# Hybrid network: masked attention, two convolutional FFNs and an mLSTM layer

A Trainium2 kernel in Tile, and a series of changes to it. Each change is traced through the code, then its result is given.

The kernel builds a list of weight parts; each step of the last loop loads and splits part j into F32R high and low halves (`wh`, `wl`), then runs the callbacks in `after` and the matmuls of part j - 2. Matmuls accumulate high and low products in PSUM tiles of tag "acc", and tag "m" serves the small products; scalar and vector evacuate them. Attention queries, keys and probabilities are transposed in 32×32 blocks by vector and put together through a DRAM tile. Activations pass through the single-slot tags hid0 to hid21 and the four-slot tag "tok". Tile derives waits from reads and writes, and a tile's slot is freed when its last access is done.

## The inputs

The reference program's inputs, by name, type and shape:

~~~text
x: float32 [1, 256, 2048]
attn_norm: float32 [1, 2048]
attn_w_qkv: float32 [1, 2048, 6144]
attn_q_gain: float32 [1, 128]
attn_k_gain: float32 [1, 128]
attn_w_o: float32 [1, 2048, 2048]
lstm_norm: float32 [1, 2048]
lstm_w_in: float32 [1, 2048, 6152]
lstm_gate_bias: float32 [1, 8]
lstm_conv_w: float32 [1, 4, 2048]
lstm_conv_b: float32 [1, 2048]
lstm_head_gain: float32 [1, 2048]
lstm_w_out: float32 [1, 2048, 2048]
ffn_norm: float32 [2, 2048]
ffn_w_up: float32 [2, 2048, 11264]
ffn_conv_w: float32 [2, 3, 11264]
ffn_conv_b: float32 [2, 11264]
ffn_w_down: float32 [2, 5632, 2048]
~~~

## The kernel

This version passes the check below.

~~~python
from contextlib import ExitStack
import numpy as np
import concourse.bass as bass
import concourse.tile as tile
from concourse import mybir
from concourse._compat import with_exitstack
F32 = mybir.dt.float32
F32R = mybir.dt.float32r
AF = mybir.ActivationFunctionType
ALU = mybir.AluOpType
AX = mybir.AxisListType
P = 128
S = 256
D = 2048
KT = D // P
NT = S // P
HEADS = 16
GRP = 4
LH = 4
FFN = 5632
FT = FFN // P
HALF = FT // 2
KH = HALF // 2
CUTS = (0, 6, 11, 17, 22)
EPS = 1e-6
NEG = -1e30
def _layout():
    at, n = {}, 0
    for name, w in (
        ("ident", 128), ("ones", 128), ("upper", 128), ("cnt", 384), ("neg", 384),
        ("g_ffn0", 16), ("g_lstm", 16), ("g_ffn1", 16),
        ("qk_gain", 2), ("gate_bias", 8), ("lconv", 16 * 5), ("fconv0", 88 * 4), ("fconv1", 88 * 4),
    ):
        at[name] = (n, n + w)
        n += w
    return at, n
SM, SMW = _layout()
def _constants():
    c = {}
    c["ident"] = np.eye(P, dtype=np.float32)
    c["ones"] = np.ones((P, P), np.float32)
    c["upper"] = np.triu(np.ones((P, P), np.float32))
    t = np.arange(S)[:, None]
    s = np.arange(S)[None, :]
    caus = t >= s
    cnt = (caus & (t - s <= 128)).astype(np.float32) + (caus & ((t - s) % 4 == 0)) + (caus & ((t - s) % 16 == 0))
    cnt = cnt.astype(np.float32)
    c["cnt"] = np.concatenate([cnt[:P, :P], cnt[P:, :]], axis=1)
    c["neg"] = np.where(c["cnt"] > 0, 0.0, NEG).astype(np.float32)
    m = np.where(s.T <= t.T, 0.0, NEG).astype(np.float32)
    negT = np.concatenate([m[:P, :], m[P:, P:]], axis=1)
    sel = np.zeros((P, LH, P), np.float32)
    for h in range(LH):
        sel[h, h, :] = -1.0
    return c, negT, sel.reshape(P, LH * P)
@with_exitstack
def hybrid_kernel(ctx: ExitStack, tc: tile.TileContext, x, small, negT, sel, g_attn, gain, w_qkv, w_o, w_gates, w_qk, w_vo,
                  w_out, w_up, w_down, out):
    nc = tc.nc
    PSUM = bass.MemoryType.PSUM
    const = ctx.enter_context(tc.tile_pool(name="const", bufs=1))
    wpool = ctx.enter_context(tc.tile_pool(name="wpool", bufs=2))
    work = ctx.enter_context(tc.tile_pool(name="work", bufs=2))
    psum = ctx.enter_context(tc.tile_pool(name="psum", bufs=4, space=PSUM))
    dram = ctx.enter_context(tc.tile_pool(name="dram", bufs=2, space=bass.MemoryType.DRAM))
    PART = 1024
    parts = []
    after = {}
    before = {}
    def unit(src, cols, fns):
        hold = {}
        for i, (n, f) in enumerate(zip(cols, fns)):
            parts.append((src, sum(cols), sum(cols[:i]), n, hold, f))
        return len(parts) - 1
    def load_split(in_parts, src, total, lo, n, hold, _):
        if lo == 0:
            hold["w"] = wpool.tile([P, 2048], F32, name="wst", tag="wst", bufs=4)
        if in_parts:
            nc.sync.dma_start(hold["w"][:, lo:lo + n], src[:, lo:lo + n])
        elif lo == 0:
            nc.sync.dma_start(hold["w"][:, :total], src)
        w = hold["w"][:, lo:lo + n]
        wh = wpool.tile([P, PART], F32R, name="wh", tag="wh", bufs=3)
        nc.scalar.activation(wh[:, :n], w, AF.Copy)
        wl = wpool.tile([P, PART], F32R, name="wl", tag="wl", bufs=3)
        nc.vector.tensor_tensor(wl[:, :n], w, wh[:, :n].bitcast(F32), op=ALU.subtract)
        return wh, wl
    def at(j, f):
        after.setdefault(j, []).append(f)
    xall = const.tile([P, KT, S], F32, name="xT")
    xT = [xall[:, k] for k in range(KT)]
    sm = const.tile([P, SMW], F32, name="sm")
    ga = const.tile([P, KT], F32, name="ga")
    def C(name):
        if name == "g_attn":
            return ga
        a, b = SM[name]
        return sm[:, a:b]
    ident = C("ident")
    ones = C("ones")
    def prep(k, gname):
        g = C(gname)[:, k:k + 1]
        xs = work.tile([P, 2 * S], F32R, name=f"xs{k}", tag=f"xs{k}", bufs=1)
        nc.scalar.activation(xs[:, :S], xT[k], AF.Copy, scale=g)
        nc.vector.scalar_tensor_tensor(xs[:, S:], xT[k], g, xs[:, :S].bitcast(F32),
                                       op0=ALU.mult, op1=ALU.subtract)
        return xs
    def square(k, first, sq_acc):
        if first:
            nc.scalar.activation(sq_acc, xT[k], AF.Square)
        else:
            sq = work.tile([P, S], F32, name="sq", tag="sq")
            nc.scalar.activation(sq, xT[k], AF.Square)
            nc.vector.tensor_tensor(sq_acc, sq_acc, sq, op=ALU.add)
    def inv_rms(dst, src, n):
        m = work.tile([P, 16], F32, name="ir", tag="ir")
        k = src.shape[-1]
        nc.vector.tensor_scalar(m[:, :k], src, 1.0 / n, EPS, op0=ALU.mult, op1=ALU.add)
        nc.gpsimd.tensor_tensor(dst, m[:, :k], mhalf[:, :k], op=ALU.pow)
    mhalf = const.tile([P, 16], F32, name="mhalf")
    nc.vector.memset(mhalf, -0.5)
    def col_factor(sq_acc):
        pss = psum.tile([P, 512], F32, name="pss", tag="m")
        for tt in range(NT):
            nc.tensor.matmul(pss[:, 2 * tt:2 * tt + 2], sq_acc[:, tt * P:(tt + 1) * P], ones[:, :2],
                             start=True, stop=True)
        col = work.tile([P, 4], F32, name="rcol", tag="rcol")
        inv_rms(col, pss[:, :4], D)
        st["col"] = col
    def row_factor():
        prow = psum.tile([P, 512], F32, name="prow", tag="m")
        for tt in range(NT):
            dg = work.tile([P, P], F32, name="dg", tag="dg")
            nc.vector.tensor_scalar(dg, ident, st["col"][:, 2 * tt:2 * tt + 1], None, op0=ALU.mult)
            nc.tensor.matmul(prow[:, tt * P:(tt + 1) * P], ones, dg, start=True, stop=True)
        r = work.tile([P, S], F32, name="rrow", tag="rrow", bufs=1)
        nc.scalar.activation(r, prow[:, :S], AF.Copy)
        st["row"] = r
    def mm_t(acc, wh, wl, base, ks, xs, first, last, turn=False):
        n = len(ks)
        def wide():
            for i, k in enumerate(ks):
                nc.tensor.matmul(acc, wh[:, (base + i) * P:(base + i + 1) * P], xs[k],
                                 start=first and i == 0, stop=last and i == n - 1)
        def narrow():
            for i, k in enumerate(ks):
                nc.tensor.matmul(acc[:, :S], wl[:, (base + i) * P:(base + i + 1) * P], xs[k][:, :S],
                                 start=False, stop=False)
        for step in ((narrow, wide) if last or turn else (wide, narrow)):
            step()
    def mm_b(accs, wh, wl, ks, xs, first, last, n=512):
        for xp, w in ((0, wh), (S, wh), (0, wl)):
            for i, k in enumerate(ks):
                for tt in range(NT):
                    nc.tensor.matmul(accs[tt], xs[k][:, xp + tt * P:xp + (tt + 1) * P], w[:, i * n:(i + 1) * n],
                                     start=first and xp == 0 and w is wh and i == 0,
                                     stop=last and w is wl and i == len(ks) - 1)
    def t_unit(src, ks, operand, post, split=None):
        ks = list(ks)
        cut = (len(ks) + 1) // 2
        hold = {}
        def mm(wh, wl, p):
            if p == 0:
                hold["a"] = acc_tile("acct")
            mine = ks[:cut] if p == 0 else ks[cut:]
            base = 0
            if split and split[0] in mine:
                base = mine.index(split[0])
                mm_t(hold["a"], wh, wl, 0, mine[:base], operand(), p == 0, False)
                split[1]()
            mm_t(hold["a"], wh, wl, base, mine[base:], operand(), p == 0 and base == 0, p == 1)
            if p == 1:
                post(hold["a"])
        return unit(src, (cut * P, (len(ks) - cut) * P),
                    [lambda wh, wl, p=p: mm(wh, wl, p) for p in range(2)])
    def acc_tile(name):
        return psum.tile([P, 512], F32, name=name, tag="acc")
    def add_halves(acc, name):
        t = work.tile([P, S], F32, name="ev", tag="ev")
        nc.scalar.activation(t, acc[:, S:], AF.Copy)
        z = work.tile([P, S], F32, name=name, tag="z", bufs=3)
        nc.vector.tensor_tensor(z, acc[:, :S], t, op=ALU.add)
        return z
    def residual(acc, k):
        nc.vector.tensor_tensor(xT[k], acc[:, :S], xT[k], op=ALU.add)
        nc.vector.tensor_tensor(xT[k], acc[:, S:], xT[k], op=ALU.add)
    def turn_blocks(srcs, tag, bufs):
        n = len(srcs)
        m = srcs[0].shape[-1] // P
        run = m * n * 32
        t = work.tile([P, 4, m, n, 32], F32, name="tb", tag=tag, bufs=bufs)
        for u, src in enumerate(srcs):
            nc.vector.transpose(t[:, :, :, u].rearrange("p j m r -> p m j r"),
                                src.rearrange("p (m j r) -> p m j r", m=m, j=4))
        d = dram.tile([4, 32, 4, run], F32, name=f"d{run}", tag=f"d{run}")
        for i in range(4):
            nc.gpsimd.dma_start(d[:, :, i].rearrange("j c x -> c j x"),
                                t[32 * i:32 * (i + 1)].rearrange("p j m n r -> p j (m n r)"))
        return d
    def fetch_blocks(d, dst):
        nc.gpsimd.dma_start(dst, d.rearrange("j c i x -> (j c) (i x)"))
    st = {}
    def start_attn():
        acc = work.tile([P, S], F32, name="sqacc", tag="sqacc", bufs=1)
        st["xs"] = []
        def stage(p):
            if p == 0:
                nc.scalar.dma_start(ga, g_attn)
            if p < 8:
                nc.sync.dma_start(xall[:, 2 * p:2 * p + 2], x[:, 2 * p:2 * p + 2, :])
            if p == 9:
                nc.sync.dma_start(sm, small)
        def operands(p):
            if p < 8:
                st["xs"] += [prep(k, "g_attn") for k in (2 * p, 2 * p + 1)]
            elif p < 12:
                for k in range(4 * p - 32, 4 * p - 28):
                    square(k, k == 0, acc)
        for p in range(12):
            before[p] = lambda p=p: (stage(p), operands(p))
        at(11, lambda: col_factor(acc))
    def b_chunk(src, xs_of, post):
        hold = {}
        def mm(wh, wl, q):
            if q == 0:
                hold["a"] = [acc_tile(f"accb{tt}") for tt in range(NT)]
            mm_b(hold["a"], wh, wl, (2 * q, 2 * q + 1), xs_of(), q == 0, q == 7)
            if q == 7:
                post(hold["a"])
        for q in range(4):
            j = unit(src[q], (1024, 1024), [lambda wh, wl, q=q, i=i: mm(wh, wl, 2 * q + i) for i in range(2)])
        return j
    qkT, PT, SMX = {}, {}, {}
    def qk_post(which, g):
        def post(accs):
            col = st["col"]
            ss = work.tile([P, 8], F32, name="ss", tag="ss")
            junk = work.tile([P, P], F32, name="junk", tag="junk")
            raw = work.tile([P, NT, 512], F32, name="raw", tag="tok", bufs=4)
            for tt in range(NT):
                r = col[:, 2 * tt:2 * tt + 1]
                nc.scalar.activation(raw[:, tt], accs[tt], AF.Copy, scale=r)
                for a in range(GRP):
                    nc.scalar.activation(junk, raw[:, tt, a * P:(a + 1) * P], AF.Square,
                                         accum_out=ss[:, tt * GRP + a:tt * GRP + a + 1])
            f = work.tile([P, 8], F32, name="qf", tag="qf")
            inv_rms(f, ss, P)
            if which == 0:
                nc.vector.tensor_scalar(f, f, float(P) ** -0.5, None, op0=ALU.mult)
            for tt in range(NT):
                for a in range(GRP):
                    z = raw[:, tt, a * P:(a + 1) * P]
                    nc.vector.tensor_scalar(z, z, f[:, tt * GRP + a:tt * GRP + a + 1], None, op0=ALU.mult)
            st["raw", which, g] = raw
        return post
    def qk_turn(which, g):
        raw = st.pop(("raw", which, g))
        d = turn_blocks([raw[:, tt] for tt in range(NT)], "tok", 4)
        t = work.tile([P, 1024], F32, name="td", tag="tok", bufs=4)
        fetch_blocks(d, t)
        st["td", which, g] = t
    def qk_take(which, g):
        v = st.pop(("td", which, g)).rearrange("p (i m r) -> p m i r", i=4, r=32)
        for a in range(0, GRP, 2):
            slot = ((0, 1, 20), (2, 3, 21))[which][(g * 2 + a // 2) % 3]
            t = work.tile([P, 512], F32, name=f"qkT{which}", tag=f"hid{slot}", bufs=1)
            nc.scalar.activation(t.rearrange("p (m i r) -> p m i r", m=4, i=4), v[:, 2 * a:2 * a + 4], AF.Copy,
                                 scale=C("qk_gain")[:, which:which + 1])
            for b in range(2):
                qkT[which, g * GRP + a + b] = t[:, b * S:(b + 1) * S]
    def scores(h):
        q, k = qkT.pop((0, h)), qkT.pop((1, h))
        ps = psum.tile([P, 512], F32, name="psc", tag="m")
        nc.tensor.matmul(ps[:, :P], q[:, :P], k[:, :P], start=True, stop=True)
        nc.tensor.matmul(ps[:, P:3 * P], q[:, P:], k, start=True, stop=True)
        sc = work.tile([P, 384], F32, name="sc", tag="z", bufs=3)
        nc.vector.tensor_tensor(sc, ps[:, :384], C("neg"), op=ALU.add)
        mx = work.tile([P, 4], F32, name="mx", tag="mx")
        den = work.tile([P, 4], F32, name="den", tag="den")
        e = work.tile([P, 384], F32, name="e", tag="y", bufs=3)
        p = work.tile([P, 384], F32, name="p", tag="sg", bufs=4)
        for tt, sl in ((0, slice(0, P)), (1, slice(P, 3 * P))):
            nc.vector.tensor_reduce(mx[:, tt:tt + 1], sc[:, sl], axis=AX.X, op=ALU.max)
        nc.vector.tensor_scalar(mx[:, 2:4], mx[:, 0:2], -1.0, None, op0=ALU.mult)
        for tt, sl in ((0, slice(0, P)), (1, slice(P, 3 * P))):
            nc.scalar.activation(e[:, sl], sc[:, sl], AF.Exp, bias=mx[:, 2 + tt:3 + tt])
            nc.vector.scalar_tensor_tensor(p[:, sl], e[:, sl], 1.0, C("cnt")[:, sl], op0=ALU.mult,
                                           op1=ALU.mult, accum_out=den[:, tt:tt + 1])
        nc.vector.reciprocal(den[:, 2:4], den[:, 0:2])
        for tt, sl in ((0, slice(0, P)), (1, slice(P, 3 * P))):
            nc.vector.tensor_scalar(p[:, sl], p[:, sl], den[:, 2 + tt:3 + tt], None, op0=ALU.mult)
        SMX[h] = p
    def p_turn(h):
        d = turn_blocks([SMX.pop(h)], "y", 3)
        t = work.tile([P, 384], F32, name=f"PT{h}", tag=f"hid{h + 4}", bufs=1)
        fetch_blocks(d, t)
        PT[h] = t.rearrange("p (i b r) -> p b i r", i=4, r=32)
    def v_post(g):
        def post(accs):
            v = work.tile([P, NT, 512], F32, name="vsb", tag="tok", bufs=4)
            for tt in range(NT):
                r = st["col"][:, 2 * tt:2 * tt + 1]
                if tt == 0:
                    nc.scalar.activation(v[:, tt], accs[tt], AF.Copy, scale=r)
                else:
                    nc.vector.tensor_scalar(v[:, tt], accs[tt], r, None, op0=ALU.mult)
            st["v", g] = v
        return post
    def hid_tile(k):
        return work.tile([P, 2 * S], F32R, name=f"hid{k}", tag=f"hid{k}", bufs=1)
    def pv(h):
        v = st["v", h // GRP]
        a = (h % GRP) * P
        t = PT.pop(h)
        po = psum.tile([P, 512], F32, name="po", tag="m")
        nc.tensor.matmul(po[:, :P], v[:, 0, a:a + P], t[:, 0], start=True, stop=True)
        nc.tensor.matmul(po[:, P:S], v[:, 0, a:a + P], t[:, 1], start=True, stop=False)
        nc.tensor.matmul(po[:, P:S], v[:, 1, a:a + P], t[:, 2], start=False, stop=True)
        o = hid_tile(h)
        nc.scalar.activation(o[:, :S], po[:, :S], AF.Copy)
        nc.vector.tensor_tensor(o[:, S:], po[:, :S], o[:, :S].bitcast(F32), op=ALU.subtract)
        HID[h] = o
    HID = {}
    def attn_units():
        for c in range(8):
            g, which = c // 2, c % 2
            post = qk_post(which, g)
            if c == 0:
                j = b_chunk([w_qkv[c, q] for q in range(4)], lambda: st["xs"], lambda accs: st.update(first=accs))
                at(12, lambda post=post: post(st.pop("first")))
                at(j + 8, lambda: qk_turn(0, 0))
                at(j + 13, lambda: qk_take(0, 0))
            else:
                j = b_chunk([w_qkv[c, q] for q in range(4)], lambda: st["xs"], post)
                at(j + 4, lambda which=which, g=g: qk_turn(which, g))
                at(j + 9, lambda which=which, g=g: qk_take(which, g))
            if which == 1:
                for a in range(GRP):
                    at(j + 10 + 2 * a, lambda h=g * GRP + a: scores(h))
                    at(j + 14 + 2 * a, lambda h=g * GRP + a: p_turn(h))
        for g in range(4):
            j = b_chunk([w_qkv[8 + g, q] for q in range(4)], lambda: st["xs"], v_post(g))
            if g < 3:
                for a in range(GRP):
                    at(j + 2 + a, lambda h=g * GRP + a: pv(h))
    def out_units(w, split_at, late, done):
        for n in range(KT):
            def post(acc, n=n):
                residual(acc, n)
                done(n)
            t_unit(w[n], range(KT), lambda: HID, post, (split_at, late) if n == 0 else None)
    def next_prep(gname, row, tag):
        def done(n):
            if n == 0:
                st["sq"] = work.tile([P, S], F32, name="sqacc", tag="sqacc", bufs=1)
                st["nxs"] = []
            st["nxs"].append(prep(n, gname))
            square(n, n == 0, st["sq"])
            if n == KT - 1:
                st["xs"] = st["nxs"]
        return done
    waiting = []
    def staged(first, post):
        if first:
            col_factor(st["sq"])
            waiting.append(post)
            return
        if waiting:
            row_factor()
            waiting.pop()()
        post()
    def conv_evac(acc, name, cname, idx, taps):
        z = add_halves(acc, name + "z")
        nc.vector.tensor_tensor(z, z, st["row"], op=ALU.mult)
        y = work.tile([P, S], F32, name=name + "y", tag="y", bufs=3)
        c = C(cname)
        b = idx * (taps + 1)
        nc.scalar.activation(y, z, AF.Identity, bias=c[:, b + taps:b + taps + 1],
                             scale=c[:, b + taps - 1:b + taps])
        for d in range(1, taps):
            w = c[:, b + taps - 1 - d:b + taps - d]
            nc.vector.scalar_tensor_tensor(y[:, d:], z[:, :S - d], w, y[:, d:], op0=ALU.mult, op1=ALU.add)
        return y
    def ffn_units(layer, done):
        fc = f"fconv{layer}"
        for half in range(2):
            for i in range(HALF):
                for s in range(2):
                    def post(acc, i=i, s=s, half=half):
                        y = conv_evac(acc, "gu"[s], fc, 2 * (half * HALF + i) + s, 3)
                        if s == 0:
                            g = work.tile([P, S], F32, name="sg", tag="sg", bufs=4)
                            nc.scalar.activation(g, y, AF.Silu)
                            st["sg"] = g
                        else:
                            pr = work.tile([P, S], F32, name="pr", tag="pr")
                            nc.vector.tensor_tensor(pr, st["sg"], y, op=ALU.mult)
                            o = hid_tile(i)
                            nc.scalar.activation(o[:, :S], pr, AF.Copy)
                            nc.vector.tensor_tensor(o[:, S:], pr, o[:, :S].bitcast(F32), op=ALU.subtract)
                            HID[i] = o
                    t_unit(w_up[layer, half * HALF + i, s], range(KT), lambda: st["xs"],
                           lambda acc, post=post, f=not (half or i or s): staged(f, lambda: post(acc)))
            for n in range(KT):
                hold = {}
                def mm(wh, wl, p, n=n, half=half, hold=hold):
                    if p == 0:
                        hold["a"] = acc_tile("acct")
                    ks = range(CUTS[p], CUTS[p + 1])
                    mm_t(hold["a"], wh, wl, 0, ks, HID, p == 0, p == 3, p == 1)
                    if p == 3:
                        residual(hold["a"], n)
                        if half == 1:
                            done(n)
                for q in range(2):
                    cols = [(CUTS[2 * q + i + 1] - CUTS[2 * q + i]) * P for i in range(2)]
                    unit(w_down[layer, half, n, q], cols,
                         [lambda wh, wl, p=2 * q + i, mm=mm: mm(wh, wl, p) for i in range(2)])
    LQ, LW, LV = {}, {}, {}
    def gates():
        wst = work.tile([P, KT, 8], F32, name="gw", tag="gw", bufs=1)
        nc.sync.dma_start(wst, w_gates)
        w = work.tile([P, KT, 16], F32R, name="gws", tag="gws", bufs=1)
        nc.scalar.activation(w[:, :, :8], wst, AF.Copy)
        nc.vector.tensor_tensor(w[:, :, 8:], wst, w[:, :, :8].bitcast(F32), op=ALU.subtract)
        st["gw"] = w
    def gate_product():
        xs = st["xs"]
        pg = psum.tile([P, 512], F32, name="pg", tag="m")
        for k in range(KT):
            nc.tensor.matmul(pg[:16], st["gw"][:, k], xs[k], start=k == 0, stop=k == KT - 1)
        st["sel"] = work.tile([P, LH * P], F32R, name="sel", tag="hid21", bufs=1)
        nc.gpsimd.dma_start(st["sel"], sel)
        st["negT"] = work.tile([P, 384], F32, name="negT", tag="hid20", bufs=1)
        nc.sync.dma_start(st["negT"], negT)
        g = work.tile([16, 2, S], F32, name="gT", tag="hid15", bufs=1)
        nc.scalar.activation(g.rearrange("p a b -> p (a b)"), pg[:16], AF.Copy)
        st["gT"] = g
    def gate_logs():
        pt = psum.tile([P, 512], F32, name="pgt", tag="m")
        for tt in range(NT):
            for a in range(2):
                c = (2 * tt + a) * 16
                nc.tensor.transpose(pt[:, c:c + 16], st["gT"][:, a, tt * P:(tt + 1) * P], ident[:16, :16])
        g = work.tile([P, NT, 8], F32, name="gg", tag="gg", bufs=1)
        nc.vector.tensor_reduce(g, pt[:, :64].rearrange("p (t a c) -> p t c a", t=NT, a=4), axis=AX.X, op=ALU.add)
        for tt in range(NT):
            nc.vector.scalar_tensor_tensor(g[:, tt], g[:, tt], st["col"][:, 2 * tt:2 * tt + 1], C("gate_bias"),
                                           op0=ALU.mult, op1=ALU.add)
        li, fp = g[:, :, 0:LH], g[:, :, LH:]
        lf = work.tile([P, NT, LH], F32, name="lf", tag="lf", bufs=1)
        t = work.tile([P, NT, LH], F32, name="lt", tag="lt", bufs=1)
        nc.scalar.activation(t, fp, AF.Abs)
        nc.scalar.activation(t, t, AF.Exp, scale=-1.0)
        nc.scalar.activation(t, t, AF.Ln, bias=ones[:, 0:1])
        nc.vector.tensor_scalar(lf, fp, 0.0, None, op0=ALU.min)
        nc.vector.tensor_tensor(lf, lf, t, op=ALU.subtract)
        st["gl"] = li, lf
    def gate_sums():
        li, lf = st["gl"]
        pf = psum.tile([P, 512], F32, name="pf", tag="m")
        up = C("upper")
        nc.tensor.matmul(pf[:, 0:4], up, lf[:, 0], start=True, stop=True)
        nc.tensor.matmul(pf[:, 4:8], ones, lf[:, 0], start=True, stop=False)
        nc.tensor.matmul(pf[:, 4:8], up, lf[:, 1], start=False, stop=True)
        F = work.tile([P, NT, LH], F32, name="Fc", tag="Fc", bufs=1)
        nc.vector.tensor_copy(F, pf[:, :8].rearrange("p (a b) -> p a b", a=NT))
        c = work.tile([P, NT, LH], F32, name="cc", tag="cc", bufs=1)
        nc.vector.tensor_tensor(c, li, F, op=ALU.subtract)
        st["gF"] = F, c
    def gate_max():
        F, c = st["gF"]
        pc = psum.tile([P, 512], F32, name="pc", tag="m")
        for tt in range(NT):
            nc.tensor.transpose(pc[:LH, tt * P:(tt + 1) * P], c[:, tt], ident)
        ab = [work.tile([LH, S], F32, name=f"cm{i}", tag=("hid14", "hid11")[i], bufs=1) for i in range(2)]
        nc.vector.tensor_scalar(ab[0], pc[:LH, :S], 0.0, None, op0=ALU.max)
        d, cur = 1, 0
        while d < S:
            a, b = ab[cur], ab[1 - cur]
            nc.vector.tensor_copy(b[:, :d], a[:, :d])
            nc.vector.tensor_tensor(b[:, d:], a[:, d:], a[:, :S - d], op=ALU.max)
            cur, d = 1 - cur, 2 * d
        st["gM"] = ab[cur]
    def gate_split():
        M = st["gM"]
        m2 = work.tile([LH, 2, S], F32R, name="m2", tag="hid15", bufs=1)
        nc.scalar.activation(m2[:, 0], M, AF.Copy)
        nc.vector.tensor_tensor(m2[:, 1], M, m2[:, 0].bitcast(F32), op=ALU.subtract)
        st["m2"] = m2
    def gate_weights(h):
        (F, c), M, m2 = st["gF"], st["gM"], st["m2"]
        pm = psum.tile([P, 512], F32, name="pm", tag="m")
        for i in range(2):
            nc.tensor.matmul(pm[:, :S], st["sel"][:LH, h * P:(h + 1) * P], m2[:, i], start=i == 0, stop=i == 1)
        ar = work.tile([P, 384], F32, name=f"ar{h}", tag=f"hid{16 + h}", bufs=1)
        nc.vector.tensor_tensor(ar[:, :S], pm[:, :S], st["negT"][:, :S], op=ALU.add)
        nc.vector.tensor_tensor(ar[:, S:], pm[:, P:S], st["negT"][:, S:], op=ALU.add)
        for tt, sl in ((0, slice(0, S)), (1, slice(S, 384))):
            nc.scalar.activation(ar[:, sl], ar[:, sl], AF.Exp, bias=c[:, tt, h:h + 1])
        st.setdefault("E", []).append(ar)
        if h < LH - 1:
            return
        pmc = psum.tile([P, 512], F32, name="pmc", tag="m")
        for tt in range(NT):
            nc.tensor.transpose(pmc[:, tt * LH:(tt + 1) * LH], M[:, tt * P:(tt + 1) * P], ident[:LH, :LH])
        en = work.tile([P, NT, LH], F32, name="en", tag="en", bufs=1)
        nc.vector.tensor_tensor(en, pmc[:, :8].rearrange("p (a b) -> p a b", a=NT), F, op=ALU.add)
        nc.scalar.activation(en, en, AF.Exp, scale=-1.0)
        st["en"] = en
    def lstm_w(h):
        ps = psum.tile([P, 512], F32, name="pls", tag="m")
        for i in range(2):
            q, k = LQ[0, h, i], LQ[1, h, i]
            nc.tensor.matmul(ps[:, :S], k[:, :P], q, start=i == 0, stop=i == 1)
        for i in range(2):
            q, k = LQ[0, h, i], LQ[1, h, i]
            nc.tensor.matmul(ps[:, S:384], k[:, P:], q[:, P:], start=i == 0, stop=i == 1)
        w = st["E"][h]
        nc.vector.scalar_tensor_tensor(w, ps[:, :384], 1.0 / 16.0, w, op0=ALU.mult, op1=ALU.mult)
        LW[h] = w
        gb = work.tile([P, 512], F32, name="gainb", tag="gainb")
        nc.sync.dma_start(gb, bass.AP(tensor=gain.tensor, offset=gain.offset + h * 512, ap=[[0, P], [1, 512]]))
        st["gain", h] = gb
    def lstm_num(h):
        w, v = LW[h], LV[h]
        pd = psum.tile([P, 512], F32, name="pd", tag="m")
        pn = [psum.tile([P, 512], F32, name=f"pn{tt}", tag="m") for tt in range(NT)]
        blk = {(0, 0): w[:, :P], (0, 1): w[:, P:S], (1, 1): w[:, S:384]}
        for tt in range(NT):
            for s in range(tt + 1):
                nc.tensor.matmul(pn[tt], blk[s, tt], v[:, s], start=s == 0, stop=s == tt)
                nc.tensor.matmul(pd[:, 2 * tt:2 * tt + 2], blk[s, tt], ones[:, :2], start=s == 0, stop=s == tt)
        num = work.tile([P, NT, 512], F32, name="num", tag="tok", bufs=4)
        ss = work.tile([P, 2], F32, name="lss", tag="lss")
        dn = work.tile([P, 4], F32, name="ldn", tag="ldn")
        for tt in range(NT):
            nc.scalar.activation(num[:, tt], pn[tt], AF.Square, accum_out=ss[:, tt:tt + 1])
            nc.scalar.activation(num[:, tt], pn[tt], AF.Copy)
        d4 = pd[:, :4].rearrange("p (a b) -> p a b", b=2)
        dd = dn.rearrange("p (a b) -> p a b", b=2)
        nc.scalar.activation(dd, d4, AF.Abs)
        nc.vector.tensor_tensor(dn[:, 0:2], dd[:, :, 0], st["en"][:, :, h], op=ALU.max)
        nc.vector.reciprocal(dn[:, 2:4], dn[:, 0:2])
        nc.vector.tensor_tensor(ss, ss, dn[:, 2:4], op=ALU.mult)
        nc.vector.tensor_tensor(ss, ss, dn[:, 2:4], op=ALU.mult)
        f = work.tile([P, 2], F32, name="lf2", tag="lf2")
        inv_rms(f, ss, 512)
        nc.vector.tensor_tensor(f, f, dn[:, 2:4], op=ALU.mult)
        for tt in range(NT):
            nc.vector.scalar_tensor_tensor(num[:, tt], num[:, tt], f[:, tt:tt + 1],
                                           st["gain", h], op0=ALU.mult, op1=ALU.mult)
        st["num", h] = num
    def lv_post(h):
        def post(accs):
            v = work.tile([P, NT, 512], F32, name="vsb", tag="tok", bufs=4)
            for tt in range(NT):
                r = st["col"][:, 2 * tt:2 * tt + 1]
                if tt == 0:
                    nc.scalar.activation(v[:, tt], accs[tt], AF.Copy, scale=r)
                else:
                    nc.vector.tensor_scalar(v[:, tt], accs[tt], r, None, op0=ALU.mult)
            LV[h] = v
        return post
    def lo_post(h):
        def post(accs):
            o = work.tile([P, NT, 512], F32, name="osb", tag="tok", bufs=4)
            num = st["num", h]
            for tt in range(NT):
                nc.scalar.activation(o[:, tt], accs[tt], AF.Sigmoid, scale=st["col"][:, 2 * tt:2 * tt + 1])
                nc.vector.tensor_tensor(o[:, tt], o[:, tt], num[:, tt], op=ALU.mult)
            st["hs", h] = o
        return post
    def hs_transpose(h):
        o = st.pop(("hs", h))
        for a in range(4):
            pt = psum.tile([P, 512], F32, name="pth", tag="m")
            for tt in range(NT):
                nc.tensor.transpose(pt[:, tt * P:(tt + 1) * P], o[:, tt, a * P:(a + 1) * P], ident)
            t = hid_tile(4 * h + a)
            nc.scalar.activation(t[:, :S], pt[:, :S], AF.Copy)
            nc.vector.tensor_tensor(t[:, S:], pt[:, :S], t[:, :S].bitcast(F32), op=ALU.subtract)
            HID[4 * h + a] = t
    def hs_turn(h):
        o = st.pop(("hs", h))
        d = turn_blocks([o[:, tt] for tt in range(NT)], "tok", 4)
        t = work.tile([P, 1024], F32, name="td", tag="tok", bufs=4)
        fetch_blocks(d, t)
        st["td", h] = t
    def hs_take(h):
        v = st.pop(("td", h)).rearrange("p (i a t r) -> p a t i r", i=4, a=4, r=32)
        for a in range(4):
            t = hid_tile(4 * h + a)
            hi = t[:, :S].rearrange("p (t i r) -> p t i r", t=NT, i=4)
            nc.scalar.activation(hi, v[:, a], AF.Copy)
            nc.vector.tensor_tensor(t[:, S:].rearrange("p (t i r) -> p t i r", t=NT, i=4), v[:, a], hi.bitcast(F32),
                                    op=ALU.subtract)
            HID[4 * h + a] = t
    def lstm_units():
        for n in range(KT):
            which, h, i = n // 8, (n % 8) // 2, n % 2
            def post(acc, n=n, which=which, h=h, i=i):
                y = conv_evac(acc, "g", "lconv", n, 4)
                t = work.tile([P, S], F32, name=f"lq{n}", tag=f"hid{4 * h + 2 * which + i}", bufs=1)
                nc.scalar.activation(t, y, AF.Silu)
                LQ[which, h, i] = t
            side = {0: gate_product, 2: gate_logs, 4: gate_sums, 6: gate_max, 8: gate_split,
                    **{9 + h: lambda h=h: gate_weights(h) for h in range(LH)}}.get(n)
            def finish(acc, post=post, n=n, side=side):
                staged(n == 0, lambda: post(acc))
                if side:
                    side()
            t_unit(w_qk[n], range(KT), lambda: st["xs"], finish)
        for h in range(LH):
            j = b_chunk([w_vo[h, 0, q] for q in range(4)], lambda: st["xs"], lv_post(h))
            at(j - 5, lambda h=h: lstm_w(h))
            at(j + 2, lambda h=h: lstm_num(h))
            j = b_chunk([w_vo[h, 1, q] for q in range(4)], lambda: st["xs"], lo_post(h))
            if h < LH - 1:
                at(j + 2, lambda h=h: hs_turn(h))
                at(j + 7, lambda h=h: hs_take(h))
    zr = work.tile([P, 512], F32R, name="zr", tag="pr")
    nc.vector.memset(zr.bitcast(F32), 0.0)
    pz = psum.tile([P, 512], F32, name="pz", tag="m")
    for _ in range(16):
        nc.tensor.matmul(pz, zr[:, :P], zr, start=True, stop=True)
    attn_units()
    out_units(w_o, 12, lambda: [pv(h) for h in range(12, 16)], next_prep("g_ffn0", True, "a"))
    ffn_units(0, next_prep("g_lstm", True, "b"))
    lstm_units()
    out_units(w_out, 12, lambda: hs_transpose(3), next_prep("g_ffn1", True, "c"))
    def store(n):
        nc.scalar.dma_start(out[:, n, :], xT[n])
    ffn_units(1, store)
    start_attn()
    before[40] = gates
    AHEAD = 2
    ready = {}
    for j in range(len(parts) + AHEAD):
        if j < len(parts):
            before.get(j, lambda: None)()
            ready[j] = load_split(j < 4, *parts[j])
        i = j - AHEAD
        if i >= 0:
            for f in after.get(i, []):
                f()
            parts[i][-1](*ready.pop(i))
def _tiles(w, kts, n):
    K, N = w.shape
    a = w.reshape(K // (kts * P), kts, P, N // n, n)
    return np.ascontiguousarray(a.transpose(3, 0, 2, 1, 4)).reshape(N // n, K // (kts * P), P, kts * n)
def kernel(**inputs):
    import concourse.bacc as _bacc
    from concourse.bass_utils import run_bass_kernel_spmd as _run
    I = {k: np.asarray(v) for k, v in inputs.items()}
    def chan(v):
        return v.reshape(-1, P).T
    small = np.empty((P, SMW), np.float32)
    def put(name, a):
        lo, hi = SM[name]
        small[:, lo:hi] = a
    consts, negT, sel = _constants()
    for name, a in consts.items():
        put(name, a)
    put("g_ffn0", chan(I["ffn_norm"][0]))
    put("g_ffn1", chan(I["ffn_norm"][1]))
    put("g_lstm", chan(I["lstm_norm"][0]))
    put("qk_gain", np.stack([I["attn_q_gain"][0], I["attn_k_gain"][0]], axis=1))
    put("gate_bias", np.broadcast_to(I["lstm_gate_bias"][0], (P, 8)))
    lc = np.concatenate([I["lstm_conv_w"][0], I["lstm_conv_b"][0][None]], axis=0)
    put("lconv", lc.reshape(5, 16, P).transpose(2, 1, 0).reshape(P, -1))
    for layer in range(2):
        fc = np.concatenate([I["ffn_conv_w"][layer], I["ffn_conv_b"][layer][None]], axis=0)
        put(f"fconv{layer}", fc.reshape(4, 2, FT, P).transpose(3, 2, 1, 0).reshape(P, -1))
    w_qkv = I["attn_w_qkv"][0]
    order = [c for g in range(4) for c in (g, 4 + g)] + [8 + g for g in range(4)]
    w_qkv = _tiles(w_qkv, 4, 512)[order]
    w_in = I["lstm_w_in"][0]
    qk = _tiles(w_in[:, :2048], KT, P)[:, 0]
    vo = _tiles(w_in[:, 2048:6144], 4, 512).reshape(2, LH, 4, P, 2048).transpose(1, 0, 2, 3, 4)
    up = np.stack([_tiles(w, KT, P)[:, 0].reshape(2, FT, P, 2048).transpose(1, 0, 2, 3) for w in I["ffn_w_up"]])
    down = np.stack([_tiles(w, KH, P).reshape(KT, 2, 2, P, KH * P).transpose(1, 0, 2, 3, 4) for w in I["ffn_w_down"]])
    arrays = {
        "x": np.ascontiguousarray(I["x"][0].T.reshape(KT, P, S).transpose(1, 0, 2)),
        "small": small,
        "negT": negT,
        "sel": sel,
        "g_attn": np.ascontiguousarray(chan(I["attn_norm"][0])),
        "gain": np.ascontiguousarray(I["lstm_head_gain"][0]),
        "w_qkv": np.ascontiguousarray(w_qkv),
        "w_o": _tiles(I["attn_w_o"][0], KT, P)[:, 0],
        "w_gates": np.ascontiguousarray(w_in[:, 6144:].reshape(KT, P, 8).transpose(1, 0, 2)),
        "w_qk": qk,
        "w_vo": np.ascontiguousarray(vo),
        "w_out": _tiles(I["lstm_w_out"][0], KT, P)[:, 0],
        "w_up": np.ascontiguousarray(up),
        "w_down": np.ascontiguousarray(down),
    }
    nc = _bacc.Bacc("TRN2", target_bir_lowering=False, num_devices=1)
    args = {}
    feed = {}
    for name, a in arrays.items():
        feed[f"in_{name}"] = np.ascontiguousarray(a)
        args[name] = nc.dram_tensor(f"in_{name}", a.shape, F32, kind="ExternalInput").ap()
    args["out"] = nc.dram_tensor("out_0", (P, KT, S), F32, kind="ExternalOutput").ap()
    with tile.TileContext(nc) as tc:
        hybrid_kernel(tc, **args)
    r = _run(nc, [feed], core_ids=[0])
    o = r.results[0]["out_0"]
    return np.ascontiguousarray(np.asarray(o).transpose(1, 0, 2).reshape(D, S).T).reshape(1, S, D)
~~~

## The check

Each version is built for the chip and then run in the instruction-level simulator with its race detector on. The run must end, and the outputs must be finite and agree with the reference within bounds. A version can fail by a data race (a PSUM bank conflict among them), a semaphore race, a deadlock, NaN or inf, wrong values, a read of memory that it has not written, or a refusal by the build. The simulator fills memory that was never written with NaN and refuses most reads of bytes that still belong to an earlier tile. Tile gives a tile its slot at its first write; tiles of one tag take their slots in the order in which the code first writes them, while other ready work may be reordered; a deadlock over slots is found when the kernel is built.

## Change 1, to the kernel above

~~~diff
--- before.py
+++ after.py
@@ -329,15 +329,16 @@
                 j = b_chunk([w_qkv[c, q] for q in range(4)], lambda: st["xs"], lambda accs: st.update(first=accs))
                 at(12, lambda post=post: post(st.pop("first")))
                 at(j + 8, lambda: qk_turn(0, 0))
-                at(j + 13, lambda: qk_take(0, 0))
+                at(j + 17, lambda: qk_take(0, 0))
             else:
                 j = b_chunk([w_qkv[c, q] for q in range(4)], lambda: st["xs"], post)
                 at(j + 4, lambda which=which, g=g: qk_turn(which, g))
-                at(j + 9, lambda which=which, g=g: qk_take(which, g))
+                at(j + 13, lambda which=which, g=g: qk_take(which, g))
             if which == 1:
+                step = 2 if g < 3 else 1
                 for a in range(GRP):
-                    at(j + 10 + 2 * a, lambda h=g * GRP + a: scores(h))
-                    at(j + 14 + 2 * a, lambda h=g * GRP + a: p_turn(h))
+                    at(j + 14 + step * a, lambda h=g * GRP + a: scores(h))
+                    at(j + 18 + step * a, lambda h=g * GRP + a: p_turn(h))
         for g in range(4):
             j = b_chunk([w_qkv[8 + g, q] for q in range(4)], lambda: st["xs"], v_post(g))
             if g < 3:
@@ -518,19 +519,27 @@
             nc.tensor.matmul(ps[:, S:384], k[:, P:], q[:, P:], start=i == 0, stop=i == 1)
         w = st["E"][h]
         nc.vector.scalar_tensor_tensor(w, ps[:, :384], 1.0 / 16.0, w, op0=ALU.mult, op1=ALU.mult)
-        LW[h] = w
+        hi = work.tile([P, 384], F32R, name="lwh", tag="z", bufs=3)
+        nc.scalar.activation(hi, w, AF.Copy)
+        lo = work.tile([P, 384], F32R, name="lwl", tag="y", bufs=3)
+        nc.vector.tensor_tensor(lo, w, hi.bitcast(F32), op=ALU.subtract)
+        LW[h] = w, hi, lo
         gb = work.tile([P, 512], F32, name="gainb", tag="gainb")
         nc.sync.dma_start(gb, bass.AP(tensor=gain.tensor, offset=gain.offset + h * 512, ap=[[0, P], [1, 512]]))
         st["gain", h] = gb
     def lstm_num(h):
-        w, v = LW[h], LV[h]
+        (w, wh, wl), (vh, vl) = LW[h], LV[h]
         pd = psum.tile([P, 512], F32, name="pd", tag="m")
         pn = [psum.tile([P, 512], F32, name=f"pn{tt}", tag="m") for tt in range(NT)]
-        blk = {(0, 0): w[:, :P], (0, 1): w[:, P:S], (1, 1): w[:, S:384]}
+        blk = {(0, 0): slice(0, P), (0, 1): slice(P, S), (1, 1): slice(S, 384)}
         for tt in range(NT):
             for s in range(tt + 1):
-                nc.tensor.matmul(pn[tt], blk[s, tt], v[:, s], start=s == 0, stop=s == tt)
-                nc.tensor.matmul(pd[:, 2 * tt:2 * tt + 2], blk[s, tt], ones[:, :2], start=s == 0, stop=s == tt)
+                b = blk[s, tt]
+                for i, (a, v) in enumerate(((wh, vh), (wh, vl), (wl, vh))):
+                    nc.tensor.matmul(pn[tt], a[:, b], v[:, s], start=s == 0 and i == 0, stop=s == tt and i == 2)
+        for tt in range(NT):
+            for s in range(tt + 1):
+                nc.tensor.matmul(pd[:, 2 * tt:2 * tt + 2], w[:, blk[s, tt]], ones[:, :2], start=s == 0, stop=s == tt)
         num = work.tile([P, NT, 512], F32, name="num", tag="tok", bufs=4)
         ss = work.tile([P, 2], F32, name="lss", tag="lss")
         dn = work.tile([P, 4], F32, name="ldn", tag="ldn")
@@ -553,14 +562,13 @@
         st["num", h] = num
     def lv_post(h):
         def post(accs):
-            v = work.tile([P, NT, 512], F32, name="vsb", tag="tok", bufs=4)
+            hi, lo = [work.tile([P, NT, 512], F32R, name=n, tag="tok", bufs=4) for n in ("vh", "vl")]
             for tt in range(NT):
                 r = st["col"][:, 2 * tt:2 * tt + 1]
-                if tt == 0:
-                    nc.scalar.activation(v[:, tt], accs[tt], AF.Copy, scale=r)
-                else:
-                    nc.vector.tensor_scalar(v[:, tt], accs[tt], r, None, op0=ALU.mult)
-            LV[h] = v
+                nc.scalar.activation(hi[:, tt], accs[tt], AF.Copy, scale=r)
+                nc.vector.scalar_tensor_tensor(lo[:, tt], accs[tt], r, hi[:, tt].bitcast(F32),
+                                               op0=ALU.mult, op1=ALU.subtract)
+            LV[h] = hi, lo
         return post
     def lo_post(h):
         def post(accs):
@@ -618,7 +626,7 @@
             j = b_chunk([w_vo[h, 1, q] for q in range(4)], lambda: st["xs"], lo_post(h))
             if h < LH - 1:
                 at(j + 2, lambda h=h: hs_turn(h))
-                at(j + 7, lambda h=h: hs_take(h))
+                at(j + 10, lambda h=h: hs_take(h))
     zr = work.tile([P, 512], F32R, name="zr", tag="pr")
     nc.vector.memset(zr.bitcast(F32), 0.0)
     pz = psum.tile([P, 512], F32, name="pz", tag="m")
~~~

The change runs qk_take, scores and p_turn of the attention one to four parts later, splits the LSTM weights and values into F32R high and low halves for lstm_num, and delays hs_take. Two things are to be checked: whether the "tok" tiles fit four buffers with vh, vl and td live together, and whether the group 3 qkT tiles in hid0 to hid3 and the HID tiles of pv take those slots in a satisfiable order.

Attention chunk c covers parts 8c to 8c+7, so its `j` is 8c+7. At 8c+19 the "tok" tiles are td of chunk c, then raw, tb and td of chunk c+1: four, and the take at 8c+20 (24 for chunk 0) ends the first. In the LSTM, td, vh, vl and num make four. "tok" fits.

`qk_take(1, 3)` now stands at part 76. Its first tile, index 6 % 3 = 0, has tag hid2. `pv(2)` stands at part 75 and writes `hid_tile(2)`, also hid2, whose earlier K tile was last read by `scores(7)` at part 51. So HID[2] takes the only hid2 slot, and qkT1 comes next.

HID[2] is read by every `w_o` unit up to n = 15. Those units share four "acc" slots, and n = 0 holds its slot until `split[1]()` has supplied HID[12]. `pv(12)` needs PT[12], `p_turn(12)` needs `scores(12)`, and `scores(12)` reads the qkT1 tile that waits for hid2. The circle is closed and the build deadlocks.

Verdict: it deadlocks.

Result: the version deadlocked.

~~~text
DeadlockException: Deadlock detected!
Tile gainb_12476 (needed by I-12477, InstDMACopy from kernel.py::528) is waiting for a slot of tag 'gainb' (without tag= or offset=, a tile's tag is its name) of pool 'work' (bufs=2); all of that tag's slots are held by gainb_11778, gainb_12121.
Tile hid0_2143 (needed by I-2144, InstActivation from kernel.py::320) is waiting for a slot of tag 'hid0' (without tag= or offset=, a tile's tag is its name) of pool 'work' (bufs=1); all of that tag's slots are held by qkT0_2028.
Tile hid1_2168 (needed by I-2169, InstActivation from kernel.py::320) is waiting for a slot of tag 'hid1' (without tag= or offset=, a tile's tag is its name) of pool 'work' (bufs=1); all of that tag's slots are held by qkT0_2030.
[cut]
~~~

## Change 2, to the kernel above

~~~diff
--- before.py
+++ after.py
@@ -329,7 +329,7 @@
                 j = b_chunk([w_qkv[c, q] for q in range(4)], lambda: st["xs"], lambda accs: st.update(first=accs))
                 at(12, lambda post=post: post(st.pop("first")))
                 at(j + 8, lambda: qk_turn(0, 0))
-                at(j + 13, lambda: qk_take(0, 0))
+                at(j + 17, lambda: qk_take(0, 0))
             else:
                 j = b_chunk([w_qkv[c, q] for q in range(4)], lambda: st["xs"], post)
                 at(j + 4, lambda which=which, g=g: qk_turn(which, g))
@@ -518,19 +518,27 @@
             nc.tensor.matmul(ps[:, S:384], k[:, P:], q[:, P:], start=i == 0, stop=i == 1)
         w = st["E"][h]
         nc.vector.scalar_tensor_tensor(w, ps[:, :384], 1.0 / 16.0, w, op0=ALU.mult, op1=ALU.mult)
-        LW[h] = w
+        hi = work.tile([P, 384], F32R, name="lwh", tag="z", bufs=3)
+        nc.scalar.activation(hi, w, AF.Copy)
+        lo = work.tile([P, 384], F32R, name="lwl", tag="y", bufs=3)
+        nc.vector.tensor_tensor(lo, w, hi.bitcast(F32), op=ALU.subtract)
+        LW[h] = w, hi, lo
         gb = work.tile([P, 512], F32, name="gainb", tag="gainb")
         nc.sync.dma_start(gb, bass.AP(tensor=gain.tensor, offset=gain.offset + h * 512, ap=[[0, P], [1, 512]]))
         st["gain", h] = gb
     def lstm_num(h):
-        w, v = LW[h], LV[h]
+        (w, wh, wl), (vh, vl) = LW[h], LV[h]
         pd = psum.tile([P, 512], F32, name="pd", tag="m")
         pn = [psum.tile([P, 512], F32, name=f"pn{tt}", tag="m") for tt in range(NT)]
-        blk = {(0, 0): w[:, :P], (0, 1): w[:, P:S], (1, 1): w[:, S:384]}
+        blk = {(0, 0): slice(0, P), (0, 1): slice(P, S), (1, 1): slice(S, 384)}
         for tt in range(NT):
             for s in range(tt + 1):
-                nc.tensor.matmul(pn[tt], blk[s, tt], v[:, s], start=s == 0, stop=s == tt)
-                nc.tensor.matmul(pd[:, 2 * tt:2 * tt + 2], blk[s, tt], ones[:, :2], start=s == 0, stop=s == tt)
+                b = blk[s, tt]
+                for i, (a, v) in enumerate(((wh, vh), (wh, vl), (wl, vh))):
+                    nc.tensor.matmul(pn[tt], a[:, b], v[:, s], start=s == 0 and i == 0, stop=s == tt and i == 2)
+        for tt in range(NT):
+            for s in range(tt + 1):
+                nc.tensor.matmul(pd[:, 2 * tt:2 * tt + 2], w[:, blk[s, tt]], ones[:, :2], start=s == 0, stop=s == tt)
         num = work.tile([P, NT, 512], F32, name="num", tag="tok", bufs=4)
         ss = work.tile([P, 2], F32, name="lss", tag="lss")
         dn = work.tile([P, 4], F32, name="ldn", tag="ldn")
@@ -553,14 +561,13 @@
         st["num", h] = num
     def lv_post(h):
         def post(accs):
-            v = work.tile([P, NT, 512], F32, name="vsb", tag="tok", bufs=4)
+            hi, lo = [work.tile([P, NT, 512], F32R, name=n, tag="tok", bufs=4) for n in ("vh", "vl")]
             for tt in range(NT):
                 r = st["col"][:, 2 * tt:2 * tt + 1]
-                if tt == 0:
-                    nc.scalar.activation(v[:, tt], accs[tt], AF.Copy, scale=r)
-                else:
-                    nc.vector.tensor_scalar(v[:, tt], accs[tt], r, None, op0=ALU.mult)
-            LV[h] = v
+                nc.scalar.activation(hi[:, tt], accs[tt], AF.Copy, scale=r)
+                nc.vector.scalar_tensor_tensor(lo[:, tt], accs[tt], r, hi[:, tt].bitcast(F32),
+                                               op0=ALU.mult, op1=ALU.subtract)
+            LV[h] = hi, lo
         return post
     def lo_post(h):
         def post(accs):
@@ -618,7 +625,7 @@
             j = b_chunk([w_vo[h, 1, q] for q in range(4)], lambda: st["xs"], lo_post(h))
             if h < LH - 1:
                 at(j + 2, lambda h=h: hs_turn(h))
-                at(j + 7, lambda h=h: hs_take(h))
+                at(j + 10, lambda h=h: hs_take(h))
     zr = work.tile([P, 512], F32R, name="zr", tag="pr")
     nc.vector.memset(zr.bitcast(F32), 0.0)
     pz = psum.tile([P, 512], F32, name="pz", tag="m")
~~~

The change splits the LSTM weights and values into F32R high and low halves that lstm_num multiplies in three products, and runs qk_take(0, 0) and hs_take later. Two things are to be checked: whether every "tok" tile, with vh, vl and the longer-lived td, finds one of four slots, and whether lwh and lwl keep their "z" and "y" slots until lstm_num has read them.

Attention chunk c has `j` = 8c+7, so `qk_take(0, 0)` stands at part 24. At `qk_turn(1, 0)`, part 19, "tok" holds the first td, then raw, tb and td of chunk 1: four. raw and tb end with that turn's transposes and DMAs, so raw of chunk 2 at part 23 has a slot.

Counted from a head's first `w_vo` part, `lv_post` writes vh and vl at 7, `lstm_num` writes num at 9, `lo_post` writes osb at 15 and `hs_turn` writes tb and td at 17. The next head's vh and vl come at 23 and its num at 25, after `hs_take` in the same list. Even with td still held, td, vh, vl and num are four, and osb and tb end through earlier code. Every tile is placed.

`lstm_w` writes lwh and lwl at 2, and `lstm_num` reads them at 9. The convolution tiles of "z" and "y" in the first FFN and the `w_qk` units come earlier in the code, those of the second FFN later, and the next head's `lstm_w` comes at 18. With three slots each, both halves stay until their matmuls have read them.

Verdict: it passes the check.

Result: the version passed the check.

## Change 3, on top of change 2

~~~diff
--- before.py
+++ after.py
@@ -262,7 +262,7 @@
     def qk_take(which, g):
         v = st.pop(("td", which, g)).rearrange("p (i m r) -> p m i r", i=4, r=32)
         for a in range(0, GRP, 2):
-            slot = ((0, 1, 20), (2, 3, 21))[which][(g * 2 + a // 2) % 3]
+            slot = ((0, 1, 20), (2, 3, 21))[which][(g * 2 + a // 2) % 3] if g < 3 else 16 + 2 * which + a // 2
             t = work.tile([P, 512], F32, name=f"qkT{which}", tag=f"hid{slot}", bufs=1)
             nc.scalar.activation(t.rearrange("p (m i r) -> p m i r", m=4, i=4), v[:, 2 * a:2 * a + 4], AF.Copy,
                                  scale=C("qk_gain")[:, which:which + 1])
@@ -333,11 +333,12 @@
             else:
                 j = b_chunk([w_qkv[c, q] for q in range(4)], lambda: st["xs"], post)
                 at(j + 4, lambda which=which, g=g: qk_turn(which, g))
-                at(j + 9, lambda which=which, g=g: qk_take(which, g))
+                at(j + 13, lambda which=which, g=g: qk_take(which, g))
             if which == 1:
+                step = 2 if g < 3 else 1
                 for a in range(GRP):
-                    at(j + 10 + 2 * a, lambda h=g * GRP + a: scores(h))
-                    at(j + 14 + 2 * a, lambda h=g * GRP + a: p_turn(h))
+                    at(j + 14 + step * a, lambda h=g * GRP + a: scores(h))
+                    at(j + 18 + step * a, lambda h=g * GRP + a: p_turn(h))
         for g in range(4):
             j = b_chunk([w_qkv[8 + g, q] for q in range(4)], lambda: st["xs"], v_post(g))
             if g < 3:
@@ -625,7 +626,7 @@
             j = b_chunk([w_vo[h, 1, q] for q in range(4)], lambda: st["xs"], lo_post(h))
             if h < LH - 1:
                 at(j + 2, lambda h=h: hs_turn(h))
-                at(j + 10, lambda h=h: hs_take(h))
+                at(j + 7, lambda h=h: hs_take(h))
     zr = work.tile([P, 512], F32R, name="zr", tag="pr")
     nc.vector.memset(zr.bitcast(F32), 0.0)
     pz = psum.tile([P, 512], F32, name="pz", tag="m")
~~~

The change runs the other qk_take calls, scores and p_turn later, moves the group 3 qkT tiles to hid16 through hid19, and runs hs_take earlier. Two things are to be checked: whether hid16 through hid19 pass from qkT to PT only after every scores call that reads them, and whether four "tok" slots and four "sg" slots hold all tiles live between qk_turn, qk_take, scores and p_turn.

Attention chunk c has `j` = 8c+7. `qk_take(0, 3)` at part 68 writes hid16 and hid17, and `qk_take(1, 3)` at part 76 writes hid18 and hid19. `scores(12)` to `scores(15)` read them at 77 to 80, and `p_turn(12)` first writes PT12 in hid16 at 81, with PT13 to PT15 following at 82 to 84. Every read stands before the first PT write, and no PT is needed by those scores, so the tags pass on in order. hid0 to hid3 are last read as qkT by `scores(9)` at 63, before `pv(0)` at 73.

At part 8c+19 "tok" holds td of chunk c, then raw, tb and td of chunk c+1, which is four. The take at 8c+20 (24 for chunk 0) ends the old td, and raw of chunk c+2 comes only at 8c+23, when raw and tb of c+1 have been turned.

In group 3 the four scores write four p tiles before `p_turn(12)`, filling "sg" exactly. In other groups `p_turn` of head a is registered before `scores` of head a+2 at the same part, so two live. Both counts fit.

Verdict: it passes the check.

Result: the version passed the check.

## Change 4, to the kernel above

~~~diff
--- before.py
+++ after.py
@@ -149,12 +149,16 @@
         for step in ((narrow, wide) if last or turn else (wide, narrow)):
             step()
     def mm_b(accs, wh, wl, ks, xs, first, last, n=512):
-        for xp, w in ((0, wh), (S, wh), (0, wl)):
-            for i, k in enumerate(ks):
-                for tt in range(NT):
-                    nc.tensor.matmul(accs[tt], xs[k][:, xp + tt * P:xp + (tt + 1) * P], w[:, i * n:(i + 1) * n],
-                                     start=first and xp == 0 and w is wh and i == 0,
-                                     stop=last and w is wl and i == len(ks) - 1)
+        for i, k in enumerate(ks):
+            h = wh[:, i * n:(i + 1) * n]
+            lo = wl[:, i * n:(i + 1) * n]
+            for tt in range(NT):
+                xh = xs[k][:, tt * P:(tt + 1) * P]
+                xl = xs[k][:, S + tt * P:S + (tt + 1) * P]
+                a = accs[tt]
+                nc.tensor.matmul(a, xh, h, start=first and i == 0, stop=False)
+                nc.tensor.matmul(a, xh, lo, start=False, stop=False)
+                nc.tensor.matmul(a, xl, h, start=False, stop=last and i == len(ks) - 1)
     def t_unit(src, ks, operand, post, split=None):
         ks = list(ks)
         cut = (len(ks) + 1) // 2
~~~

The change reorders mm_b so that each k and token tile issues its high-high, high-low and low-high products back to back, instead of one full pass per product. Two things are to be checked: whether start is set on exactly the first matmul into each of the accs banks across a chunk, and whether the same three products reach each accs entry, with stop on the last.

Each entry of `accs` is an `acc_tile`, [P, 512] in F32: 2 KiB, one bank. `b_chunk` passes `first` as q == 0, with `ks` (0, 1). For each `tt`, `start=first and i == 0` is set on the product `xh`, `h` of k = 0 alone, and that is the first matmul into that bank. The Trainium skill's page "PSUM — Partial Sum Buffer" says that the first matmul of a group clears the written bits of its own bank only, so the start for `accs[1]`, issued after three matmuls into `accs[0]`, leaves those sums alone. Start falls once per bank.

A part has two k values and each `wh`, `wl` is 1024 columns wide, so the 512-column slices `h` and `lo` of i = 0 and 1 cover it. `xh` and `xl` are the columns at `tt * P` and `S + tt * P`, as in the former passes.

Each k gives `accs[tt]` the products xh·h, xh·lo and xl·h: 16 k values, 48 matmuls per bank in both orders. The last, xl·h of k = 15, carries `stop`. The same sum is formed, in another order.

Verdict: it passes the check.

Result: the version passed the check.

## Change 5, on top of change 3

~~~diff
--- before.py
+++ after.py
@@ -329,7 +329,7 @@
                 j = b_chunk([w_qkv[c, q] for q in range(4)], lambda: st["xs"], lambda accs: st.update(first=accs))
                 at(12, lambda post=post: post(st.pop("first")))
                 at(j + 8, lambda: qk_turn(0, 0))
-                at(j + 17, lambda: qk_take(0, 0))
+                at(j + 13, lambda: qk_take(0, 0))
             else:
                 j = b_chunk([w_qkv[c, q] for q in range(4)], lambda: st["xs"], post)
                 at(j + 4, lambda which=which, g=g: qk_turn(which, g))
@@ -626,7 +626,7 @@
             j = b_chunk([w_vo[h, 1, q] for q in range(4)], lambda: st["xs"], lo_post(h))
             if h < LH - 1:
                 at(j + 2, lambda h=h: hs_turn(h))
-                at(j + 7, lambda h=h: hs_take(h))
+                at(j + 10, lambda h=h: hs_take(h))
     zr = work.tile([P, 512], F32R, name="zr", tag="pr")
     nc.vector.memset(zr.bitcast(F32), 0.0)
     pz = psum.tile([P, 512], F32, name="pz", tag="m")
~~~

The change runs qk_take(0, 0) four parts earlier and hs_take three parts later. Two things are to be checked: whether the td tile of hs_turn can keep its "tok" slot past the next lv_post, with vh, vl and num also needing slots, and whether qk_take(0, 0) at its new part finds td written and hid0 and hid1 free.

Counted from head h's first `w_vo` part, `hs_turn` stands at 17, `lv_post` of the next head at 23, and `hs_take` at 15 + 10 = 25. By 23, num of head h was read in `lo_post` at 15, and osb and tb end with the transposes and DMAs of `hs_turn`. td, vh and vl then hold three slots.

`lstm_num` of the next head also stands at 25 but is registered one iteration later, so `hs_take` comes first in the list. Even were td still held, num would be the fourth tile of four. The LQ tiles of head h, in the tags that `hs_take` writes, were read by `lstm_w(h)` at 2. td can stay.

`qk_turn(0, 0)` at part 15 sets `st["td", 0, 0]`, and `qk_take(0, 0)` now pops it at 7 + 13 = 20; Tile makes the copies wait for the fetch DMA. No earlier line writes tag hid0 or hid1, so both are free. The first reader is `scores(0)` at part 29, after `qk_take(1, 0)` at 28. td, raw, tb and the second td fill "tok" at 19, and the take at 20 ends the first.

Verdict: it passes the check.

Result: the version passed the check.

## Change 6, to the kernel above

~~~diff
--- before.py
+++ after.py
@@ -87,8 +87,7 @@
         return wh, wl
     def at(j, f):
         after.setdefault(j, []).append(f)
-    xall = const.tile([P, KT, S], F32, name="xT")
-    xT = [xall[:, k] for k in range(KT)]
+    xT = [const.tile([P, S], F32, name=f"xT{k}") for k in range(KT)]
     sm = const.tile([P, SMW], F32, name="sm")
     ga = const.tile([P, KT], F32, name="ga")
     def C(name):
@@ -203,11 +202,14 @@
     def start_attn():
         acc = work.tile([P, S], F32, name="sqacc", tag="sqacc", bufs=1)
         st["xs"] = []
+        def load_x(*ks):
+            for k in ks:
+                nc.sync.dma_start(xT[k], x[:, k, :])
         def stage(p):
             if p == 0:
-                nc.scalar.dma_start(ga, g_attn)
+                nc.sync.dma_start(ga, g_attn)
             if p < 8:
-                nc.sync.dma_start(xall[:, 2 * p:2 * p + 2], x[:, 2 * p:2 * p + 2, :])
+                load_x(2 * p, 2 * p + 1)
             if p == 9:
                 nc.sync.dma_start(sm, small)
         def operands(p):
@@ -429,8 +431,8 @@
         pg = psum.tile([P, 512], F32, name="pg", tag="m")
         for k in range(KT):
             nc.tensor.matmul(pg[:16], st["gw"][:, k], xs[k], start=k == 0, stop=k == KT - 1)
-        st["sel"] = work.tile([P, LH * P], F32R, name="sel", tag="hid21", bufs=1)
-        nc.gpsimd.dma_start(st["sel"], sel)
+        st["sel"] = work.tile([P, LH * P], F32, name="sel", tag="hid21", bufs=1)
+        nc.sync.dma_start(st["sel"], sel)
         st["negT"] = work.tile([P, 384], F32, name="negT", tag="hid20", bufs=1)
         nc.sync.dma_start(st["negT"], negT)
         g = work.tile([16, 2, S], F32, name="gT", tag="hid15", bufs=1)
@@ -482,32 +484,25 @@
             nc.vector.tensor_tensor(b[:, d:], a[:, d:], a[:, :S - d], op=ALU.max)
             cur, d = 1 - cur, 2 * d
         st["gM"] = ab[cur]
-    def gate_split():
-        M = st["gM"]
-        m2 = work.tile([LH, 2, S], F32R, name="m2", tag="hid15", bufs=1)
-        nc.scalar.activation(m2[:, 0], M, AF.Copy)
-        nc.vector.tensor_tensor(m2[:, 1], M, m2[:, 0].bitcast(F32), op=ALU.subtract)
-        st["m2"] = m2
-    def gate_weights(h):
-        (F, c), M, m2 = st["gF"], st["gM"], st["m2"]
-        pm = psum.tile([P, 512], F32, name="pm", tag="m")
-        for i in range(2):
-            nc.tensor.matmul(pm[:, :S], st["sel"][:LH, h * P:(h + 1) * P], m2[:, i], start=i == 0, stop=i == 1)
-        ar = work.tile([P, 384], F32, name=f"ar{h}", tag=f"hid{16 + h}", bufs=1)
-        nc.vector.tensor_tensor(ar[:, :S], pm[:, :S], st["negT"][:, :S], op=ALU.add)
-        nc.vector.tensor_tensor(ar[:, S:], pm[:, P:S], st["negT"][:, S:], op=ALU.add)
-        for tt, sl in ((0, slice(0, S)), (1, slice(S, 384))):
-            nc.scalar.activation(ar[:, sl], ar[:, sl], AF.Exp, bias=c[:, tt, h:h + 1])
-        st.setdefault("E", []).append(ar)
-        if h < LH - 1:
-            return
+    def gate_weights():
+        (F, c), M = st["gF"], st["gM"]
+        args = []
+        for h in range(LH):
+            pm = psum.tile([P, 512], F32, name="pm", tag="m")
+            nc.tensor.matmul(pm[:, :S], st["sel"][:LH, h * P:(h + 1) * P], M, start=True, stop=True)
+            ar = work.tile([P, 384], F32, name=f"ar{h}", tag=f"hid{16 + h}", bufs=1)
+            nc.vector.tensor_tensor(ar[:, :S], pm[:, :S], st["negT"][:, :S], op=ALU.add)
+            nc.vector.tensor_tensor(ar[:, S:], pm[:, P:S], st["negT"][:, S:], op=ALU.add)
+            for tt, sl in ((0, slice(0, S)), (1, slice(S, 384))):
+                nc.scalar.activation(ar[:, sl], ar[:, sl], AF.Exp, bias=c[:, tt, h:h + 1])
+            args.append(ar)
         pmc = psum.tile([P, 512], F32, name="pmc", tag="m")
         for tt in range(NT):
             nc.tensor.transpose(pmc[:, tt * LH:(tt + 1) * LH], M[:, tt * P:(tt + 1) * P], ident[:LH, :LH])
         en = work.tile([P, NT, LH], F32, name="en", tag="en", bufs=1)
         nc.vector.tensor_tensor(en, pmc[:, :8].rearrange("p (a b) -> p a b", a=NT), F, op=ALU.add)
         nc.scalar.activation(en, en, AF.Exp, scale=-1.0)
-        st["en"] = en
+        st["E"], st["en"] = args, en
     def lstm_w(h):
         ps = psum.tile([P, 512], F32, name="pls", tag="m")
         for i in range(2):
@@ -604,8 +599,7 @@
                 t = work.tile([P, S], F32, name=f"lq{n}", tag=f"hid{4 * h + 2 * which + i}", bufs=1)
                 nc.scalar.activation(t, y, AF.Silu)
                 LQ[which, h, i] = t
-            side = {0: gate_product, 2: gate_logs, 4: gate_sums, 6: gate_max, 8: gate_split,
-                    **{9 + h: lambda h=h: gate_weights(h) for h in range(LH)}}.get(n)
+            side = {0: gate_product, 2: gate_logs, 4: gate_sums, 6: gate_max, 9: gate_weights}.get(n)
             def finish(acc, post=post, n=n, side=side):
                 staged(n == 0, lambda: post(acc))
                 if side:
~~~

The change gives each xT block its own const tile and load, makes sel an F32 tile loaded on the sync queue, and replaces gate_split and per-head gate_weights with one call multiplying sel by M directly. Two things are to be checked: whether each xT{k} tile has a slot of its own in the bufs=1 pool, and whether M in hid14 stays valid until gate_weights has read it.

`const` has bufs=1, and a tile without `tag=` goes by its name. The names xT0 to xT15 are sixteen tags with one slot each, together 16 × 256 F32 values per partition, the size of the former `xall`. `load_x(2 * p, 2 * p + 1)` for p below 8 fills all sixteen, and `prep`, `square` and `residual` reach each through `xT[k]`, so Tile orders them on its load.

`gate_max` runs beside n = 6 and doubles d from 1 to 128. Eight swaps leave `cur` at 0, so M is `ab[0]` in hid14. `gate_weights` runs beside n = 9 and reads M in four matmuls and two transposes. The next writer of hid14 is the LQ tile of n = 14, later in the code, so M stays valid.

`sel` and M are both F32, so the operands match, and each product gives -M of head h. The Trainium skill's page "DMA: Bandwidth & Descriptors" ties casting to the gpsimd queue; F32 to F32 is a plain copy, which the sync queue may issue. The four pm tiles and pmc rotate through four "m" slots, and `st["E"]` is set before `lstm_w(0)`.

Verdict: it passes the check.

Result: the version passed the check.
